# A change to a kernel

A Trainium2 kernel in raw Bass. Each change is traced through the code before it is run; then its result is given, and at the end why.

## The inputs

From the reference program:

~~~python
D_MODEL = 1024
BATCH = 1
SEQ = 256
DEPTH = 2
DEC_BATCH = 1
DEC_SEQ = 32
PAST_LEN = 256
CHUNK = 64
BLOCK = 16
GLA_HEADS = 4
GLA_DK = 48
GLA_DV = 96
GLA_GATE_RANK = 16
GLA_TAU = 16.0
HG_HEADS = 4
HG_DK = 64
HG_DV = 96
RG_WIDTH = 256
RG_BLOCKS = 4
RG_BLOCK_DIM = RG_WIDTH // RG_BLOCKS
RG_CONV = 4
RG_C = 8.0
MIX_WIDTH = GLA_HEADS * GLA_DV + HG_HEADS * HG_DV + RG_WIDTH
MEM_LEN = 256
XA_HEADS = 4
XA_DH = D_MODEL // XA_HEADS
D_FF = 2816
N_EXPERTS = 8
TOP_K = 2
N_DENSE = (DEPTH + 1) // 2
N_MOE = DEPTH // 2
EPS = 1e-6
IN_SIZES = (GLA_HEADS * GLA_DK, GLA_HEADS * GLA_DK, GLA_HEADS * GLA_DV, GLA_HEADS * GLA_DV, GLA_GATE_RANK,
            HG_HEADS * HG_DK, HG_HEADS * HG_DK, HG_HEADS * HG_DV, HG_HEADS * HG_DV,
            RG_WIDTH, RG_WIDTH)
IN_WIDTH = sum(IN_SIZES)
kernel_name = 'hymba_gla_hgrn2_rglru_stream_step'
~~~

The reference program's inputs, by name, type and shape:

~~~text
x_prompt: float32 [1, 256, 1024]
x_sample: float32 [1, 32, 1024]
state_gla: float32 [2, 1, 4, 48, 96]
state_hgrn: float32 [2, 1, 4, 64, 96]
state_rglru: float32 [2, 1, 256]
state_conv: float32 [2, 1, 3, 256]
cache_mem_k: float32 [2, 1, 256, 4, 256]
cache_mem_v: float32 [2, 1, 256, 4, 256]
mem_prompt: float32 [1, 256, 1024]
norm_mix: float32 [2, 1024]
norm_xattn: float32 [2, 1024]
norm_ffn: float32 [2, 1024]
norm_mem: float32 [2, 1024]
norm_final: float32 [1024]
w_in: float32 [2, 1024, 2960]
gla_wa2: float32 [2, 16, 192]
gla_ba: float32 [2, 192]
gla_onorm: float32 [2, 384]
hg_lb: float32 [2, 256]
hg_onorm: float32 [2, 384]
rg_conv_w: float32 [2, 4, 256]
rg_conv_b: float32 [2, 256]
rg_wr: float32 [2, 4, 64, 64]
rg_br: float32 [2, 256]
rg_wi: float32 [2, 4, 64, 64]
rg_bi: float32 [2, 256]
rg_lambda: float32 [2, 256]
w_out: float32 [2, 1024, 1024]
xa_wq: float32 [2, 1024, 1024]
xa_wk: float32 [2, 1024, 1024]
xa_wv: float32 [2, 1024, 1024]
xa_wo: float32 [2, 1024, 1024]
ffd_w1: float32 [1, 1024, 2816]
ffd_w3: float32 [1, 1024, 2816]
ffd_w2: float32 [1, 2816, 1024]
moe_router: float32 [1, 1024, 8]
moe_w1: float32 [1, 8, 1024, 2816]
moe_w3: float32 [1, 8, 1024, 2816]
moe_w2: float32 [1, 8, 2816, 1024]
~~~

## The kernel

This version passes the check below. Parts that the changes do not touch are left out, as marked.

~~~python
from contextlib import ExitStack
import numpy as np
import concourse.bass as bass
from concourse import mybir
F32 = mybir.dt.float32
F32R = mybir.dt.float32r
I32 = mybir.dt.int32
U32 = mybir.dt.uint32
ALU = mybir.AluOpType
ACT = mybir.ActivationFunctionType
AX = mybir.AxisListType
P = 128
D = 1024
KD = D // P
TP, TS = 256, 32
T = TP + TS
TILES = [(0, 128), (128, 128), (256, 32)]
LAYERS = 2
DK_G, DK_H, DV = 48, 64, 96
HEADS = 8
PAIRS = 4
RANK = 16
# ... lines 23 to 26 left out
FT = DFF // P
STEPS = FT // 2
# ... lines 29 to 35 left out
GQ, GK, GV, GR, GA, HQ, HF, HI, HGT, RX, RGT, INW = (
    0, 192, 384, 768, 1152, 1168, 1424, 1680, 2064, 2448, 2704, 2960)
SLOT = 2048
RING = 11
DSLOTS = 3
UNITS_E = 3 * STEPS
SPLITS = 3
def dense_units():
    units = []
    for l in range(LAYERS):
        for key, a, b in (("in", RX, RX + 256), ("in", RGT, RGT + 256), ("in", HF, HF + 256),
                          ("in", GR + 192, GA + RANK), ("in", HQ, HQ + 256),
                          ("in", GV, GV + 192), ("in", GV + 192, GV + 384),
                          ("in", HI, HI + 192), ("in", HI + 192, HI + 384),
                          ("in", GR, GR + 192), ("in", HGT, HGT + 192), ("in", HGT + 192, HGT + 384)):
            units.append((key, l, a, b))
        for key in ("wk", "wv"):
# ... lines 53 to 56 left out
        for key in ("wq", "wo"):
# ... lines 58 to 87 left out
CHUNK_NO = {}
for _i, (_tag, _e) in enumerate(PLAN):
    CHUNK_NO[_tag, sum(1 for t, _ in PLAN[:_i] if t == _tag)] = _i
def emptied(tag, n):
    i = CHUNK_NO[tag, n]
    return sum(1 for _, e in PLAN[:i + 1] if e == PLAN[i][1])
def layer_program(nc, x_prompt, x_sample, state_gla, state_hgrn, state_rglru, state_conv, cache_mem_k, cache_mem_v,
# ... lines 95 to 99 left out
    units = dense_units()
    at = {}
    rows_y = nc.dram_tensor("moe_rows", [2 * T + C, D], F32, kind="Internal").ap()
    with ExitStack() as ctx:
# ... lines 104 to 106 left out
        def over(name, shape, offset, dt=F32R):
            return nc.alloc_sbuf_tensor_at(name, shape, dt, offset=offset)
        def sem(name):
            return ctx.enter_context(nc.semaphore(name))
        def view(base, off, *dims):
            n = int(np.prod(dims))
            flat = base[:, off:off + n]
            if len(dims) == 1:
                return flat
            names = " ".join("abcd"[i] for i in range(len(dims)))
            return flat.rearrange(f"p ({names}) -> p {names}", **{"abcd"[i]: dims[i] for i in range(1, len(dims))})
        ring = sb("ring", [P, RING * SLOT])
        xT = sb("xT", [P, KD, T])
        hT = sb("hT", [P, KD, T])
        memT = sb("memT", [P, KD, MEM])
        wqk = sb("wqk", [P, 2, KD, 256])
        kp = sb("kp", [P, 2, D])
        vp = sb("vp", [P, 2, D])
# ... lines 125 to 142 left out
        sq = sb("sq", [P, KD, T])
        more_rounds = sb("more_rounds", [1, 1], I32)
        zrow = sb("zrow", [P, P])
        ps = ctx.enter_context(nc.psum_tensor("ps", [P, 8, 512], F32))
        UP = DSLOTS * SLOT
# ... lines 148 to 160 left out
        kts = view(ring, UP + 2048, KD, MEM)
        qx = view(ring, UP + 4096, KD, T)
        ks = view(ring, UP + 6912, 2, D)
        vs = view(ring, UP + 8960, 2, D)
# ... lines 165 to 172 stand in the diff
        v_tok = view(low, 0, 3, HEADS * DV)
        o_t = view(low, 2304, HEADS, T)
        a_comp = view(low, 2304, 2, 3, 4, CH)
        kd_tok = view(low, 2304 + 768, 3, 512)
        gate = view(low, 4608, HEADS, T)
# ... lines 178 to 218 left out
        ox_hi = over("ox_hi", [P, KD, T], at["low"] + 4 * 2304)
        ox_lo = over("ox_lo", [P, KD, T], at["hT"])
        ff_hi = over("ff_hi", [P, FT, T], at["ring"] + 4 * UP)
        ff_lo = over("ff_lo", [P, FT, T], at["ring"] + 4 * (UP + FT * T))
# ... lines 223 to 229 stand in the diff
        selT = over("selT", [P, T], at["low"] + 4 * 7256)
        y_hi = over("y_hi", [P, D], at["low"] + 4 * 3072)
        y_lo = over("y_lo", [P, D], at["low"] + 4 * 4096)
        acc01 = over("acc01", [P, 2, D], at["sq"], F32)
# ... lines 234 to 240 left out
        unit_in = [sem(f"unit_in{i}") for i in range(DSLOTS)]
# ... lines 242 to 247 left out
        wqk_in = sem("wqk_in")
# ... lines 249 to 253 left out
        chunk_ready = sem("chunk_ready")
# ... lines 255 to 268 left out
        normed = sem("normed")
# ... lines 270 to 328 left out
        selT_ready = sem("selT_ready")
        ring_free = sem("ring_free")
# ... lines 331 to 336 stand in the diff
        h1_silu = sem("h1_silu")
        ff_hi_done = sem("ff_hi_done")
        ff_split = sem("ff_split")
        w2_half = sem("w2_half")
        kv_stored = sem("kv_stored")
# ... lines 342 to 361 left out
        for key, l, a, b in units:
# ... lines 363 to 380 left out
            else:
                unit_last.append(CHUNK_NO["dn", a])
        landed, total = [], [0] * DSLOTS
        for n, (key, l, a, b) in enumerate(units):
            total[n % DSLOTS] += 32 if key == "out" else 16
# ... lines 386 to 392 stand in the diff
        NORMED = {0: 0, 3: KD, 5: 2 * KD, 6: 3 * KD}
        def unit_used(eng, n):
            key, l, a, b = units[n]
            if key == "w2" and b == 0:
# ... lines 397 to 406 stand in the diff
            if kind == 2:
                return 3 * s + 6 if s < STEPS - 2 else s + 2 * STEPS
            return (2 * s if s < 2 else 3 * s - 2) + kind
        of_unit = {unit_of(kind, s): (kind, s) for s in range(STEPS) for kind in range(3)}
# ... lines 411 to 415 left out
        def _(sp):
# ... lines 417 to 421 left out
            for n, (key, l, a, b) in enumerate(units):
                if n == 2:
                    sp.dma_start(mtok[:, :, :], mem_prompt[0].rearrange("(t p) d -> p t d", p=P)).then_inc(mem_in, 16)
                if (key, l, a) in qk_of:
                    if l:
                        sp.wait_ge(chunk_ready, CHUNK_NO["k", 2 * l - 1] + 1)
                    else:
                        sp.wait_ge(zeroed, 2)
                    for i, off in enumerate((GQ, GK)):
                        for h in range(4):
                            sp.dma_start(wqk[:, i, :, 64 * h:64 * h + DK_G],
                                         w_in[l][:, off + DK_G * h:off + DK_G * (h + 1)].rearrange(
                                             by_feature, p=P)).then_inc(wqk_in, 16)
# ... lines 435 to 437 left out
                if key == "out":
                    sp.dma_start(slot(n, 10, P)[0:DV, 0:8, :],
                                 w_out[l][0:HEADS * DV, a:b].rearrange("(k p) n -> p k n", p=DV)).then_inc(arrived, 16)
                    sp.dma_start(slot(n, 10, P)[:, 8:10, :],
                                 w_out[l][HEADS * DV:, a:b].rearrange(by_feature, p=P)).then_inc(arrived, 16)
# ... lines 443 to 446 left out
                else:
                    sp.dma_start(slot(n, KD, b - a),
                                 mats[key][l][:, a:b].rearrange(by_feature, p=P)).then_inc(arrived, 16)
            def load(it, e, u, first=False):
                kind, s = of_unit[u]
                if u >= RING or not first:
                    sp.wait_ge(lo_done, it * UNITS_E + u - RING + 1)
                elif moe_slot(u) < DSLOTS:
                    sp.wait_ge(chunk_ready, DENSE_LAST)
# ... lines 456 to 469 left out
            sp.wait_ge(chunk_ready, CHUNK_NO["xt", 5] + 1)
            sp.dma_start(gain[:, :], norm_final.rearrange("(o d) -> o d", o=1).to_broadcast([P, D])).then_inc(gain_in, 16)
# ... lines 472 to 484 left out
        def _(pool):
# ... lines 486 to 490 left out
            def sum_tiles(i, moves={}):
                for k in range(1, KD - 1):
# ... lines 493 to 497 left out
                    pool.tensor_tensor(sq[:, 0, :], sq[:, 0, :], sq[:, k, :], ALU.add).then_inc(sq_summed, 1)
# ... lines 499 to 519 left out
            for l in range(LAYERS):
                if l:
# ... lines 522 to 524 left out
                    pool.wait_ge(chunk_ready, CHUNK_NO["wo", 8 * l - 1] + 1)
# ... lines 526 to 529 left out
                for h in range(4):
                    r0 = 64 * (h % 2)
                    pool.dma_start(s_init[r0:r0 + DK_G, h // 2, :], state_gla[l, 0, h]).then_inc(layer_in, 16)
# ... lines 533 to 539 stand in the diff
                pool.wait_ge(act_emptied, emptied("kv", 16 * l + 7))
                pool.dma_start(mem_k_p[l, 0].rearrange("(t p) h d -> p t (h d)", p=P), kp[:, :, :]).then_inc(kv_stored, 16)
                def store_values():
                    pool.wait_ge(act_emptied, emptied("kv", 16 * l + 15))
                    pool.dma_start(mem_v_p[l, 0].rearrange("(t p) h d -> p t (h d)", p=P), vp[:, :, :]).then_inc(kv_stored, 16)
# ... lines 545 to 557 left out
            pool.wait_ge(chunk_ready, DENSE_LAST)
# ... lines 559 to 589 left out
            pool.wait_ge(kv_stored, 16 * 2 * LAYERS)
        @block.tensor
        def _(pe):
            state = {"c": 0, "u": 0, "m": 0}
            def mm(out, lhsT, rhs, first, last):
                return nc.tensor.matmul(out, lhsT, rhs, start=first, stop=last)
            def open_bank(tag):
                c = state["c"]
                assert PLAN[c][0] == tag, (c, PLAN[c], tag)
                if c >= 4:
                    who = PLAN[c - 4][1]
                    n = sum(1 for _, e in PLAN[:c - 3] if e == who)
                    pe.wait_ge(act_emptied if who == "A" else dve_emptied, n)
                return c % 4
            def close_bank(ins):
                ins.then_inc(chunk_ready, 1)
                state["c"] += 1
            def next_unit(*dims):
                n = state["u"]
# ... lines 609 to 628 stand in the diff
                return mm(out, xl, wh, False, last)
            def project_split(tag, w, m0, act_hi, act_lo, wait_tile=None):
                b = open_bank(tag)
                for k in range(KD):
                    if wait_tile is not None:
# ... lines 634 to 639 stand in the diff
            def project_tokens(tag, w, width, act, t0, rows):
                b = open_bank(tag)
                for k in range(KD):
                    last = mm(ps[0:rows, b, 0:width], act[:, k, t0:t0 + rows], w[:, k, 0:width], k == 0, k == KD - 1)
# ... lines 644 to 699 left out
            def turn_h(n):
# ... lines 701 to 703 left out
                b_ = open_bank("htok")
                for j_ in range(4):
                    last_ = nc.tensor.transpose(ps[0:rows_, b_, P * j_:P * j_ + P], xg[:, 4 * g_ + j_, t0_:t0_ + rows_],
                                                ident[:, :])
# ... lines 708 to 726 stand in the diff
                        for g in range(2):
                            b = open_bank("mem")
# ... lines 729 to 731 left out
                            close_bank(last)
                pe.wait_ge(u_ready, l + 1)
                pe.wait_ge(layer_in, 16 * (9 + 16 * (l + 1)))
                for i in range(2):
# ... lines 736 to 756 stand in the diff
                    last = mm(ps[:, 4 + j, 0:T], wa2[:, l, P * j:P * j + P], gaT[0:RANK, :], True, True)
                last.then_inc(gla_pre, 1)
                values()
                pe.wait_ge(act_emptied, emptied("hq", 2 * l + 1))
# ... lines 761 to 774 left out
                if l:
                    pe.wait_ge(stored, 16 * 16 * l)
                    pe.wait_ge(kv_stored, 16 * 2 * l)
# ... lines 778 to 987 left out
            def expert(it, last_one):
# ... lines 989 to 1000 left out
                def turn(s):
                    pe.wait_ge(act_ready, it * STEPS + s + 1)
                    if s:
                        pe.wait_ge(a_split, it * STEPS + s)
# ... lines 1005 to 1008 left out
                def down(s):
                    if s == 0:
                        pe.wait_ge(y_scaled, it + 1)
                    pe.wait_ge(a_split, it * STEPS + s + 1)
# ... lines 1013 to 1053 left out
        def _(act):
# ... lines 1055 to 1059 left out
            def take(tag):
# ... lines 1061 to 1064 left out
                act.wait_ge(chunk_ready, c + 1)
                st["c"] += 1
                return c % 4
            def f(out, in_, func, **kw):
                return nc.scalar.activation(out, in_, func, **kw)
# ... lines 1070 to 1081 stand in the diff
                    unit_hi(before.get(d, 0))
                    wait_tile(d)
                    if i in SPLIT_NORM:
                        f(h_hi[:, d, :], xT[:, d, :], ACT.Copy, scale=par[:, gains + d:gains + d + 1]
                          ).then_inc(h_hi_done, 1)
                    f(sq[:, d, :], xT[:, d, :], ACT.Square).then_inc(squares_ready, 1)
# ... lines 1088 to 1111 left out
            act.dma_start(stage2[0:8, 0:DV], gla_onorm.rearrange("l (h v) -> (l h) v", v=DV)).then_inc(params_in, 16)
            act.dma_start(stage2[8:16, 0:DV], hg_onorm.rearrange("l (h v) -> (l h) v", v=DV)).then_inc(params_in, 16)
            for par_ in range(2):
                act.dma_start(stage2[16:20, 64 * par_:64 * par_ + DK_G],
# ... lines 1116 to 1123 stand in the diff
                    f(drv[:, 36:40], drv[:, 36:40], ACT.Exp, scale=-1.0).then_inc(sp_exp, 1)
                for j in range(2):
                    b = take("rx")
                    if l:
# ... lines 1128 to 1142 stand in the diff
                    for t in range(2):
                        link(f(msq[:, :], mtok[:, t, :], ACT.Square, accum_out=drv[:, v_ms + t:v_ms + t + 1]))
                    link(f(drv[:, v_ms:v_ms + 2], drv[:, v_ms:v_ms + 2], ACT.Ln, scale=1.0 / D, bias=epsc[:, 0:1]))
                    link(f(drv[:, v_ms:v_ms + 2], drv[:, v_ms:v_ms + 2], ACT.Exp, scale=-0.5))
                    for t in range(2):
                        link(f(mtok[:, t, :], mtok[:, t, :], ACT.Copy, scale=drv[:, v_ms + t:v_ms + t + 1]))
                    act.sem_inc(mem_normed, 1)
# ... lines 1150 to 1155 stand in the diff
                            b = take("mem")
                            f(memT[:, 4 * g:4 * g + 4, P * t:P * t + P],
                              ps[:, b, :].rearrange("p (j m) -> p j m", m=P), ACT.Copy).then_inc(act_emptied, 1)
# ... lines 1159 to 1165 left out
                f(gaT[0:RANK, :], ps[0:RANK, b, 0:T], ACT.Copy).then_inc(act_emptied, 1)
                def gate_copy(h):
                    b_ = take("gate")
                    f(gate[0:DV, h, :], ps[0:DV, b_, 0:T], ACT.Copy).then_inc(act_emptied, 1)
# ... lines 1170 to 1176 left out
                def value_copy(n):
                    for t, (t0, rows) in enumerate(TILES):
                        b_ = take("v")
                        f(v_tok[0:rows, t, 192 * n:192 * n + 192], ps[0:rows, b_, 0:192], ACT.Copy).then_inc(act_emptied, 1)
                def kv_copy(j0, n):
                    for j in range(j0, j0 + n):
# ... lines 1183 to 1185 left out
                        f(dst[:, j % 2, o:o + 256], ps[:, b_, 0:256], ACT.Copy).then_inc(act_emptied, 1)
# ... lines 1187 to 1205 left out
                act.wait_ge(beta2_ready, l + 1)
                link(f(tn[:, :, :], tn[:, :, :], ACT.Ln))
# ... lines 1208 to 1224 stand in the diff
                act.wait_ge(chunk_ready, CHUNK_NO["gate", 8 * l + 7] + 1)
                unit_hi()
                act.wait_ge(kdec_ready, l + 1)
                f(e_t[:, :, :], b_t[:, :, :], ACT.Exp).then_inc(e_exp, 1)
                if l:
                    act.wait_ge(kv_stored, 16 * 2 * l)
# ... lines 1231 to 1236 left out
                for t, (t0, rows) in enumerate(TILES):
                    b = take("kdt")
                    f(kd_tok[0:rows, t, :], ps[0:rows, b, :], ACT.Copy).then_inc(act_emptied, 1)
# ... lines 1240 to 1249 left out
                f(gate[0:DV, :, :], gate[0:DV, :, :], ACT.Silu).then_inc(gate_silu, 1)
                kv_copy(10, 2)
                nc.scalar.preload_act_table_set("natural_log_exp_and_others")
                for h in range(HEADS):
# ... lines 1254 to 1259 left out
                    f(osq[0:DV, h, :], ps[0:DV, 4 + h % 4, 0:T], ACT.Square).then_inc(osq_ready, 1)
                    f(o_t[0:DV, h, :], ps[0:DV, 4 + h % 4, 0:T], ACT.Copy).then_inc(o_taken, 1)
                for h in range(HEADS):
# ... lines 1263 to 1265 left out
                    f(osq[0:DV, h, :], ps[0:DV, b, 0:T], ACT.Ln, scale=1.0 / DV, bias=epsc[0:DV, 0:1]).then_inc(act_emptied, 1)
                    act.wait_ge(act_emptied, emptied("oss", 8 * l + h))
                    f(osq[0:DV, h, :], osq[0:DV, h, :], ACT.Exp, scale=-0.5).then_inc(ors_ready, 1)
# ... lines 1269 to 1280 left out
                def turn_copy(t):
                    t0, rows = TILES[t]
                    for g in range(2):
                        b_ = take("pt")
                        f(pt[:, 4 * g:4 * g + 4, t0:t0 + rows],
                          ps[:, b_, :].rearrange("p (j m) -> p j m", m=P)[:, :, 0:rows], ACT.Copy).then_inc(act_emptied, 1)
# ... lines 1287 to 1291 left out
                for d in range(KD):
                    c = CHUNK_NO["ox", 8 * l + d]
                    act.wait_ge(chunk_ready, c + 1)
                    f(ox_hi[:, d, :], ps[:, c % 4, 0:T], ACT.Copy).then_inc(h_hi_done, 1)
                if l == 0:
                    norm(2, added("wo", 0), {2: 1, 4: 1, 6: 1, 8: 1}, c_ff)
                if l == 0:
                    for step in range(STEPS):
# ... lines 1300 to 1303 left out
                        for i in (2 * step, 2 * step + 1):
                            act.wait_ge(dve_emptied, emptied("h3", i))
                            f(ff_hi[:, i, :], prod[:, i % 2, :], ACT.Copy).then_inc(ff_hi_done, 1)
            def htok_copy(n):
# ... lines 1308 to 1312 left out
                f(htok[0:rows, t, 512 * g:512 * g + 512], ps[0:rows, b_, :], ACT.Copy).then_inc(act_emptied, 1)
            nc.scalar.preload_act_table_set("natural_log_exp_and_others")
            act.wait_ge(kv_stored, 16 * 2 * LAYERS)
            for d in range(KD):
# ... lines 1317 to 1322 left out
                f(xg[:, d, :], xT[:, d, :], ACT.Copy, scale=par[:, gains:gains + 1]).then_inc(xg_ready, 1)
                f(sq[:, d, :], xT[:, d, :], ACT.Square).then_inc(squares_ready, 1)
# ... lines 1325 to 1332 left out
            f(rs_tok[:, 0:2], ps[:, 4, 0:2], ACT.Copy).then_inc(rs_copied, 1)
            f(rs_tok[0:TS, 2:3], ps[0:TS, 4, 2:3], ACT.Copy).then_inc(rs_copied, 1)
            act.wait_ge(rs_copied, 2)
            act.wait_ge(act_emptied, emptied("htok", 5))
            for t, (t0, rows) in enumerate(TILES):
                f(htok[0:rows, t, :], htok[0:rows, t, :], ACT.Copy, scale=rs_tok[0:rows, t:t + 1]).then_inc(htok_ready, 1)
            def gather_hi(n):
                act.wait_ge(gathered, n)
                f(hg_hi[:, 0:5, :], ps[:, 5, 0:5 * C].rearrange("p (j m) -> p j m", m=C), ACT.Copy)
                f(hg_hi[:, 5:8, :], ps[:, 7, 0:3 * C].rearrange("p (j m) -> p j m", m=C), ACT.Copy).then_inc(hg_hi_done, 1)
            def weight_hi(it, u):
                act.wait_ge(moe_in[moe_slot(u)], it * (16 * UNITS_E // RING) + 16 * (u // RING + 1))
                act.wait_ge(w_used, it * UNITS_E + u + 1)
                f(view(w_hi, (u % SPLITS) * SLOT, SLOT), view(ring, moe_slot(u) * SLOT, SLOT),
                  ACT.Copy).then_inc(hi_done, 1)
            def expert(it, last_one):
# ... lines 1349 to 1351 left out
                def act_hi(s):
                    act.wait_ge(a_turned, it * STEPS + s + 1)
                    f(a_hi[:, s % 2, :, :], ps[:, 4, 0:2 * C].rearrange("p (j m) -> p j m", m=C),
                      ACT.Copy).then_inc(a_hi_done, 1)
# ... lines 1356 to 1360 left out
                if last_one:
                    act.wait_ge(sel_turned, 1)
                    f(selT[0:C, :], ps[0:C, 6, 0:T], ACT.Copy).then_inc(selT_ready, 1)
# ... lines 1364 to 1382 left out
            def x_copy(t):
                rows = TILES[t][1]
                for g in range(2):
                    b_ = take("xt")
                    if t == 2:
                        act.wait_ge(chunk_ready, CHUNK_NO["xt", 5] + 1)
                    f(acc[t][:, 512 * g:512 * g + 512], ps[0:rows, b_, :], ACT.Copy).then_inc(act_emptied, 1)
# ... lines 1390 to 1405 left out
            for half in range(2):
                f(y_hi[0:C, 512 * half:512 * half + 512], ps[0:C, 2 + half, :], ACT.Copy).then_inc(y_hi_done, 1)
# ... lines 1408 to 1416 left out
        def _(dve):
# ... lines 1418 to 1423 left out
            def take(tag):
# ... lines 1425 to 1428 left out
                dve.wait_ge(chunk_ready, c + 1)
                st["c"] += 1
                return c % 4
# ... lines 1432 to 1442 stand in the diff
                    dve.wait_ge(h_hi_done, H_BASE[i] + k + 1)
                    V.scalar_tensor_tensor(out=low_tile[:, k, :], in0=xT[:, k, :], scalar=par[:, gains + k:gains + k + 1],
                                           in1=h_hi[:, k, :].bitcast(F32), op0=ALU.mult, op1=ALU.subtract
                                           ).then_inc(h_split, 1)
                for d in range(KD):
                    unit_lo(before.get(d, 0))
                    b_ = take(tag)
                    if scaled:
                        link(V.tensor_tensor(prod[:, d % 2, :], ps[:, b_, 0:T], rstd[:, :], ALU.mult))
                        V.tensor_tensor(xT[:, d, :], xT[:, d, :], prod[:, d % 2, :], ALU.add).then_inc(dve_emptied, 1)
                    else:
                        V.tensor_tensor(xT[:, d, :], xT[:, d, :], ps[:, b_, 0:T], ALU.add).then_inc(dve_emptied, 1)
                    if split and d:
                        low_part(d - 1)
                if split:
                    low_part(KD - 1)
                unit_lo(before.get(KD, 0))
            def norm(i, gains):
                dve.wait_ge(rstd_ready, i + 1)
# ... lines 1462 to 1467 stand in the diff
            for t, (t0, rows) in enumerate(TILES):
# ... lines 1469 to 1477 left out
            b = take("par")
# ... lines 1479 to 1485 stand in the diff
                    link(V.tensor_tensor(drv[:, 40:42], lb[:, 0:2], lb[:, 2:4], ALU.max))
                    link(V.tensor_tensor(drv[:, 32:34], lb[:, 0:2], drv[:, 40:42], ALU.subtract))
                    link(V.tensor_tensor(drv[:, 34:36], lb[:, 2:4], drv[:, 40:42], ALU.subtract))
                    link(V.tensor_scalar(drv[:, 40:44], lam, -1.0, None, ALU.mult))
# ... lines 1490 to 1495 stand in the diff
                    m_f = view(low, 256, CH)
# ... lines 1497 to 1523 left out
                    link(V.tensor_scalar(p_c, p_c, 2.0, None, ALU.mult))
# ... lines 1525 to 1530 stand in the diff
                dve.wait_ge(act_emptied, emptied("rx", 2 * l + 1))
# ... lines 1532 to 1547 left out
                dve.wait_ge(dve_step, st["s"])
                V.sem_inc(u_ready, 1)
# ... lines 1550 to 1555 stand in the diff
                    V.tensor_scalar(k_t[:, 2 + j, :], e_t[:, 2 + j, :], drv[:, v_kA + c_:v_kA + c_ + 1],
                                    drv[:, v_kB + c_:v_kB + c_ + 1], ALU.mult, ALU.add)
# ... lines 1558 to 1563 stand in the diff
                    ins = V.tensor_scalar(memg[:, k, :], memT[:, k, :], par[:, c_mem + 8 * l + k:c_mem + 8 * l + k + 1],
                                          None, ALU.mult)
# ... lines 1566 to 1588 left out
                def level_e(i):
# ... lines 1590 to 1594 left out
                    V.tensor_tensor(ev[:, :, h:2 * h], bv[:, :, h:2 * h], mid, ALU.subtract).then_inc(e_ready, 1)
# ... lines 1596 to 1640 left out
                level_take(1)
                for i in range(1, 5):
# ... lines 1643 to 1648 stand in the diff
                                        ALU.subtract).then_inc(e_ready, 1)
                        unit_lo(2)
                    if i == 3:
                        dve.wait_ge(mg_hi_done, l + 1)
                        V.tensor_tensor(mg_lo[:, :, :], memg[:, :, :], mg_hi[:, :, :].bitcast(F32),
                                        ALU.subtract).then_inc(mg_split, 1)
# ... lines 1655 to 1678 left out
                for h in range(HEADS):
                    col = 4 * l + h if h < 4 else 8 + 4 * l + h - 4
                    dve.wait_ge(o_taken, 8 * l + h + 1)
                    V.scalar_tensor_tensor(out=o_t[0:DV, h, :], in0=o_t[0:DV, h, :], scalar=par2[0:DV, col:col + 1],
                                           in1=gate[0:DV, h, :], op0=ALU.mult, op1=ALU.mult).then_inc(dve_step, 1)
                    st["s"] += 1
                for h in range(HEADS):
                    dve.wait_ge(dve_step, done + h + 1)
                    dve.wait_ge(ors_ready, 8 * l + h + 1)
                    V.tensor_tensor(o_t[0:DV, h, :], o_t[0:DV, h, :], osq[0:DV, h, :], ALU.mult).then_inc(mix_ready, 1)
# ... lines 1689 to 1703 left out
                def maxima(t, g):
# ... lines 1705 to 1707 left out
                    m0 = 2 * g
# ... lines 1709 to 1743 left out
                if l == 0:
                    for step in range(STEPS):
# ... lines 1746 to 1756 left out
                        unit_lo()
                        for i in (2 * step, 2 * step + 1):
# ... lines 1759 to 1765 stand in the diff
            V.memset(cols[:, 6:9], 0.0)
            V.memset(rs_tok[:, :], 0.0).then_inc(htok_zero, 1)
# ... lines 1768 to 1813 left out
            def gather_lo(n):
# ... lines 1815 to 1817 left out
                V.tensor_tensor(hg_lo[:, 5:8, :], ps[:, 7, 0:3 * C].rearrange("p (j m) -> p j m", m=C),
                                hg_hi[:, 5:8, :].bitcast(F32), ALU.subtract).then_inc(hg_ready, 1)
# ... lines 1820 to 1822 left out
            def weight_lo(it, u):
                dve.wait_ge(hi_done, it * UNITS_E + u + 1)
                off = (u % SPLITS) * SLOT
                V.tensor_tensor(view(w_lo, off, SLOT), view(ring, moe_slot(u) * SLOT, SLOT),
                                view(w_hi, off, SLOT).bitcast(F32), ALU.subtract).then_inc(lo_done, 1)
            def expert(it, last_one):
                def multiply(s):
                    dve.wait_ge(silu_ready, it * STEPS + s + 1)
                    V.tensor_tensor(a_tok[0:C, s % 2, :], sil[0:C, s % 2, :], ps[0:C, s % 2, 256:512],
                                    ALU.mult).then_inc(act_ready, 1)
                def act_lo(s):
                    dve.wait_ge(a_hi_done, it * STEPS + s + 1)
                    V.tensor_tensor(a_lo[:, s % 2, :, :], ps[:, 4, 0:2 * C].rearrange("p (j m) -> p j m", m=C),
                                    a_hi[:, s % 2, :, :].bitcast(F32), ALU.subtract).then_inc(a_split, 1)
# ... lines 1837 to 1871 left out
            def add_back(i, t):
# ... lines 1873 to 1876 left out
                ins = V.scalar_tensor_tensor(out=acc[t], in0=y_in[0:rows, t, :], scalar=cols[0:rows, 9 - 3 * i + t:10 - 3 * i + t],
# ... lines 1878 to 1925 left out
def kernel(**inputs):
# ... lines 1927 to 1932 left out
    for name in _INS:
        a = _np.ascontiguousarray(inputs[name])
        arrays[f"in_{name}_dram"] = a
        args.append(nc.dram_tensor(f"in_{name}_dram", a.shape, _mybir.dt.from_np(a.dtype), kind="ExternalInput").ap())
    for i, shape in enumerate(_OUTS):
        args.append(nc.dram_tensor(f"out_{i}_dram", shape, _mybir.dt.float32, kind="ExternalOutput").ap())
# ... lines 1939 to 1941 left out
~~~

## The check

Each version is built for the chip and then run in the instruction-level simulator with its race detector on. The run must end, and the outputs must be finite and agree with the reference within bounds. A version can fail by a data race, a semaphore race, a deadlock, NaN or inf, wrong values, a read of memory that it has not written, or a refusal by the build. The simulator fills memory that was never written with NaN and refuses most reads of bytes that still belong to an earlier tile.

## Change 1, to the kernel above

~~~diff
--- before.py
+++ after.py
@@ -165,8 +165,8 @@
         pt = view(ring, UP + 11008, 8, T)
         prob = view(ring, UP + 13312, 3, 4, MEM)
         xtok = view(ring, UP, 3, D)
-        mtok = view(ring, UP + 6912, 2, D)
-        msq = view(ring, UP + 8960, D)
+        mtok = view(ring, UP + 9984, 2, D)
+        msq = view(ring, UP + 12032, D)
         stage = view(ring, UP + 6144, P)
         stage2 = view(ring, UP + 6272, P)
         prod = view(ring, UP + 12672, 2, T)
@@ -223,7 +223,11 @@
         dw_hi = [over("dw_hi0", [P, SLOT], at["low"] + 4 * 4608), over("dw_hi1", [P, SLOT], at["low"] + 4 * 7488)]
         mg_hi = over("mg_hi", [P, KD, MEM], at["low"] + 4 * 7488)
         mg_lo = over("mg_lo", [P, KD, MEM], at["ring"] + 4 * (UP + 13056))
-        kvw_hi = [over("kvw_hi0", [P, SLOT], at["sq"]), over("kvw_hi1", [P, SLOT], at["hT"])]
+        kvw_hi = [over("kvw_hi0", [P, SLOT], at["hT"]), over("kvw_hi1", [P, SLOT], at["sq"])]
+        inw_hi = [over("inw_hi0", [P, SLOT], at["kp"]), over("inw_hi1", [P, SLOT], at["vp"])]
+        in_hi = over("in_hi", [P, KD, T], at["sq"])
+        in_lo = over("in_lo", [P, KD, T], at["ring"] + 4 * (UP + 6912))
+        wqk_lo = over("wqk_lo", [P, 2 * SLOT], at["wqk"])
         dw_lo = over("dw_lo", [P, DSLOTS * SLOT], at["ring"])
         w_hi = over("w_hi", [P, SPLITS * SLOT], at["hT"])
         w_lo = over("w_lo", [P, SPLITS * SLOT], at["hT"] + 4 * SPLITS * SLOT)
@@ -331,6 +335,8 @@
         dw_hi_done = sem("dw_hi_done")
         dw_split = sem("dw_split")
         h_hi_done = sem("h_hi_done")
+        in_hi_done = sem("in_hi_done")
+        in_split = sem("in_split")
         mg_hi_done = sem("mg_hi_done")
         mg_split = sem("mg_split")
         h_split = sem("h_split")
@@ -386,7 +392,21 @@
             landed.append(total[n % DSLOTS])
         DENSE_LAST = CHUNK_NO["wo", 8 * LAYERS - 1] + 1
         ATT_LAST = CHUNK_NO["ox", 8 * LAYERS - 1] + 1
-        SPLIT_UNITS = [n for n, unit in enumerate(units) if unit[0] != "in" and unit[0] != "out"]
+        def is_split(key, l, a, b):
+            return key != "out" and not (key == "in" and (GV <= a < GR or HI <= a < HGT))
+        SEQ = []
+        for n, unit in enumerate(units):
+            if is_split(*unit):
+                SEQ.append(n)
+            if unit[0] == "in" and unit[2] == RGT:
+                SEQ += [("qk", unit[1], 0), ("qk", unit[1], 1)]
+        KINDS = []
+        for entry in SEQ:
+            key = "in" if isinstance(entry, tuple) else units[entry][0]
+            KINDS.append({"in": "in", "wk": "kv", "wv": "kv", "out": "out"}.get(key, "dw"))
+        NTH = [KINDS[:m].count(kind) for m, kind in enumerate(KINDS)]
+        PLACE_BEFORE = [next((p for p in range(m) if KINDS[p] == kind and NTH[p] == NTH[m] - 2), None)
+                        for m, kind in enumerate(KINDS)]
         H_BASE = {1: 0, 2: 2 * KD, 4: 3 * KD}
         SPLIT_NORM = {1: 0, 2: KD, 4: 2 * KD}
         POOLED = [1, 2, 3, 4, 5]
@@ -397,10 +417,27 @@
                 eng.wait_ge(w2_half, a + 1)
             else:
                 eng.wait_ge(chunk_ready, unit_last[n] + 1)
-        def hi_place(n, m):
-            return (kvw_hi if units[n][0] in ("wk", "wv") else dw_hi)[m % 2]
-        def unit_words(n):
-            return STEPS * P if units[n][0] == "w2" else SLOT
+        def split_used(eng, m):
+            if isinstance(SEQ[m], tuple):
+                _, l, i = SEQ[m]
+                eng.wait_ge(chunk_ready, CHUNK_NO["qk"[i], 2 * l + 1] + 1)
+            else:
+                unit_used(eng, SEQ[m])
+        def hi_place(m):
+            return {"in": inw_hi, "kv": kvw_hi, "dw": dw_hi}[KINDS[m]][NTH[m] % 2]
+        def split_words(m):
+            if isinstance(SEQ[m], tuple):
+                return SLOT
+            key, l, a, b = units[SEQ[m]]
+            return STEPS * P if key == "w2" else KD * (b - a) if key == "in" else SLOT
+        def split_source(m):
+            if isinstance(SEQ[m], tuple):
+                return wqk[:, SEQ[m][2], :, :].rearrange("p k n -> p (k n)")
+            return slot(SEQ[m], split_words(m))
+        def lo_place(m):
+            if isinstance(SEQ[m], tuple):
+                return view(wqk_lo, SLOT * SEQ[m][2], SLOT)
+            return view(dw_lo, (SEQ[m] % DSLOTS) * SLOT, split_words(m))
         def slot(n, *dims):
             return view(ring, (n % DSLOTS) * SLOT, *dims)
         def unit_of(kind, s):
@@ -533,7 +570,7 @@
                     pool.dma_start(s_init[r0:r0 + DK_H, 2 + h // 2, :], state_hgrn[l, 0, h]).then_inc(layer_in, 16)
                 if l:
                     sum_tiles(3 * l)
-                pool.wait_ge(chunk_ready, CHUNK_NO[("dn", 7) if l else ("mem", 3)] + 1)
+                pool.wait_ge(chunk_ready, CHUNK_NO["gate", 8 * l + 7] + 1)
                 link(pool.memset(a_full[:, :, :, :, :], 0.0))
                 link(pool.memset(s_all[:, 0, :, :], 0.0))
                 pool.sem_inc(work_zeroed, 1)
@@ -609,20 +646,14 @@
                 state["u"] += 1
                 pe.wait_ge(unit_in[n % DSLOTS], landed[n])
                 return slot(n, *dims)
-            def project(tag, w, m0, m, rhs, n, fresh=None):
-                b = open_bank(tag)
-                for k in range(KD):
-                    if fresh is not None:
-                        pe.wait_ge(normed, NORMED[fresh] + k + 1)
-                    last = mm(ps[0:m, b, 0:n], w[:, k, m0:m0 + m], rhs[:, k, 0:n], k == 0, k == KD - 1)
-                close_bank(last)
             def next_split_unit(*dims):
-                n, m = state["u"], state["m"]
-                assert SPLIT_UNITS[m] == n
-                state["u"] += 1
+                m = state["m"]
+                if not isinstance(SEQ[m], tuple):
+                    assert SEQ[m] == state["u"]
+                    state["u"] += 1
                 state["m"] += 1
                 pe.wait_ge(dw_split, m + 1)
-                return view(hi_place(n, m), 0, *dims), view(dw_lo, (n % DSLOTS) * SLOT, *dims)
+                return view(hi_place(m), 0, *dims), lo_place(m).rearrange("p (a b) -> p a b", b=dims[1])
             def split_mm(out, xh, xl, wh, wl, first, last):
                 mm(out, xh, wh, first, False)
                 mm(out, xh, wl, False, False)
@@ -634,6 +665,14 @@
                         wait_tile(k)
                     last = split_mm(ps[:, b, 0:T], w[0][:, k, m0:m0 + P], w[1][:, k, m0:m0 + P],
                                     act_hi[:, k, :], act_lo[:, k, :], k == 0, k == KD - 1)
+                close_bank(last)
+            def project(tag, w, m0, m, fresh=None):
+                b = open_bank(tag)
+                for k in range(KD):
+                    if fresh is not None:
+                        pe.wait_ge(in_split, KD * fresh + k + 1)
+                    last = split_mm(ps[0:m, b, 0:T], w[0][:, k, m0:m0 + m], w[1][:, k, m0:m0 + m],
+                                    in_hi[:, k, :], in_lo[:, k, :], k == 0, k == KD - 1)
                 close_bank(last)
             def norm_tile(i):
                 return lambda k: pe.wait_ge(h_split, SPLIT_NORM[i] + k + 1)
@@ -708,19 +747,19 @@
                 close_bank(last_)
             for l in range(LAYERS):
                 sum_squares(3 * l)
-                w = next_unit(KD, 256)
+                w = next_split_unit(KD, 256)
                 for j in range(2):
-                    project("rx", w, P * j, P, hT, T, 3 * l if j == 0 else None)
-                w = next_unit(KD, 256)
+                    project("rx", w, P * j, P, l if j == 0 else None)
+                w = next_split_unit(KD, 256)
                 for j in range(2):
-                    project("rgt", w, P * j, P, hT, T)
-                pe.wait_ge(wqk_in, 128 * (l + 1))
-                for i, tag in enumerate("qk"):
+                    project("rgt", w, P * j, P)
+                for tag in "qk":
+                    w = next_split_unit(KD, 256)
                     for j in range(2):
-                        project(tag, wqk[:, i], P * j, P, hT, T)
-                w = next_unit(KD, 256)
+                        project(tag, w, P * j, P)
+                w = next_split_unit(KD, 256)
                 for j in range(2):
-                    project("hf", w, P * j, P, hT, T)
+                    project("hf", w, P * j, P)
                 if l == 0:
                     pe.wait_ge(mem_normed, 1)
                     for t in range(2):
@@ -736,21 +775,21 @@
                     for j in range(2):
                         last = mm(ps[:, 4 + 2 * i + j, 0:T], wri[:, i, j, :], u_t[:, j, :], True, True)
                 last.then_inc(ri_ready, 1)
-                w = next_unit(KD, 208)
-                project("ga", w, 192, RANK, hT, T)
+                w = next_split_unit(KD, 208)
+                project("ga", w, 192, RANK)
                 for j in range(2):
-                    project("gate", w, DV * j, DV, hT, T)
-                w = next_unit(KD, 256)
+                    project("gate", w, DV * j, DV)
+                w = next_split_unit(KD, 256)
                 for j in range(2):
-                    project("hq", w, P * j, P, hT, T)
+                    project("hq", w, P * j, P)
                 def values():
                     w_ = next_unit(KD, 192)
                     for t0, rows in TILES:
                         project_tokens("v", w_, 192, hT, t0, rows)
                 def gates():
-                    w_ = next_unit(KD, 192)
+                    w_ = next_split_unit(KD, 192)
                     for j in range(2):
-                        project("gate", w_, DV * j, DV, hT, T)
+                        project("gate", w_, DV * j, DV)
                 pe.wait_ge(ri_used, l + 1)
                 pe.wait_ge(act_emptied, emptied("ga", l))
                 for j in range(2):
@@ -1070,12 +1109,14 @@
             def unit_hi(count=1):
                 for _ in range(count):
                     m = st["m"]
-                    n = SPLIT_UNITS[m]
                     st["m"] += 1
-                    act.wait_ge(unit_in[n % DSLOTS], landed[n])
-                    if m >= 2:
-                        unit_used(act, SPLIT_UNITS[m - 2])
-                    f(view(hi_place(n, m), 0, unit_words(n)), slot(n, unit_words(n)), ACT.Copy).then_inc(dw_hi_done, 1)
+                    if isinstance(SEQ[m], tuple):
+                        act.wait_ge(wqk_in, 128 * (SEQ[m][1] + 1))
+                    else:
+                        act.wait_ge(unit_in[SEQ[m] % DSLOTS], landed[SEQ[m]])
+                    if PLACE_BEFORE[m] is not None:
+                        split_used(act, PLACE_BEFORE[m])
+                    f(view(hi_place(m), 0, split_words(m)), split_source(m), ACT.Copy).then_inc(dw_hi_done, 1)
             def norm(i, wait_tile, before={}, gains=None):
                 nc.scalar.preload_act_table_set("natural_log_exp_and_others")
                 for d in range(KD):
@@ -1116,8 +1157,16 @@
                                gla_ba.rearrange("l (g two k) -> (l g) two k", two=2, k=DK_G)[:, par_, :]
                                ).then_inc(params_in, 16)
             for l in range(LAYERS):
+                if l:
+                    act.wait_ge(kv_stored, 16 * 2 * l)
+                else:
+                    unit_hi()
                 norm(3 * l, added("dn", 0) if l else lambda d: act.wait_ge(resid_done, 1),
-                     {d: 2 for d in range(KD - 1)} if l else {})
+                     {d: 2 if d < KD - 1 else 1 for d in range(KD)} if l else {})
+                for k in range(KD):
+                    act.wait_ge(normed, NORMED[3 * l] + k + 1)
+                    f(in_hi[:, k, :], hT[:, k, :], ACT.Copy).then_inc(in_hi_done, 1)
+                unit_hi()
                 if l == 0:
                     act.wait_ge(drv_ready, 2)
                     f(drv[:, 32:36], drv[:, 32:36], ACT.Exp).then_inc(lb_exp, 1)
@@ -1128,15 +1177,19 @@
                         act.wait_ge(qdec_ready, l)
                     f(xc[:, j, 3:3 + TP], ps[:, b, 0:TP], ACT.Copy)
                     f(xc[:, j, 6 + TP:6 + TP + TS], ps[:, b, TP:T], ACT.Copy).then_inc(act_emptied, 1)
+                unit_hi()
                 for j in range(2):
                     b = take("rgt")
                     f(gb[:, j, :], ps[:, b, 0:T], ACT.Gelu_apprx_tanh).then_inc(act_emptied, 1)
+                unit_hi()
                 for j in range(2):
                     b = take("q")
                     f(q_t[:, j, :], ps[:, b, 0:T], ACT.Copy, scale=float(DK_G) ** -0.5).then_inc(act_emptied, 1)
+                unit_hi()
                 for j in range(2):
                     b = take("k")
                     f(k_t[:, j, :], ps[:, b, 0:T], ACT.Copy).then_inc(act_emptied, 1)
+                unit_hi()
                 if l == 0:
                     act.wait_ge(mem_in, 16)
                     act.wait_ge(drv_ready, 1)
@@ -1150,6 +1203,7 @@
                 for j in range(2):
                     b = take("hf")
                     f(e_t[:, 2 + j, :], ps[:, b, 0:T], ACT.Tanh, scale=0.5).then_inc(act_emptied, 1)
+                unit_hi()
                 if l == 0:
                     for t in range(2):
                         for g in range(2):
@@ -1208,17 +1262,21 @@
                 f(tn[:, :, :], tn[:, :, :], ACT.Exp, scale=0.5).then_inc(beta_ready, 1)
                 value_copy(2)
                 level_exp(1)
+                unit_hi()
                 value_copy(3)
                 level_exp(2)
+                unit_hi()
                 gate_copy(0)
                 gate_copy(1)
                 level_exp(3)
+                unit_hi()
                 gate_copy(4)
                 gate_copy(5)
                 level_exp(4)
                 act.wait_ge(memg_ready, l + 1)
                 f(mg_hi[:, :, :], memg[:, :, :], ACT.Copy).then_inc(mg_hi_done, 1)
                 gate_copy(6)
+                act.wait_ge(chunk_ready, CHUNK_NO["v", 12 * l + 11] + 1)
                 unit_hi()
                 gate_copy(7)
                 level_exp(5)
@@ -1432,11 +1490,10 @@
             def unit_lo(count=1):
                 for _ in range(count):
                     m = st["m"]
-                    n = SPLIT_UNITS[m]
                     st["m"] += 1
                     dve.wait_ge(dw_hi_done, m + 1)
-                    V.tensor_tensor(view(dw_lo, (n % DSLOTS) * SLOT, unit_words(n)), slot(n, unit_words(n)),
-                                    view(hi_place(n, m), 0, unit_words(n)).bitcast(F32), ALU.subtract).then_inc(dw_split, 1)
+                    V.tensor_tensor(lo_place(m), split_source(m), view(hi_place(m), 0, split_words(m)).bitcast(F32),
+                                    ALU.subtract).then_inc(dw_split, 1)
             def add_residual(tag, before={}, split=None, scaled=False):
                 def low_part(k):
                     i, gains, low_tile = split
@@ -1462,6 +1519,11 @@
                 for k in range(KD):
                     V.scalar_tensor_tensor(out=hT[:, k, :], in0=xT[:, k, :], scalar=par[:, gains + k:gains + k + 1],
                                            in1=rstd[:, :], op0=ALU.mult, op1=ALU.mult).then_inc(normed, 1)
+            def norm_lo(l):
+                for k in range(KD):
+                    dve.wait_ge(in_hi_done, KD * l + k + 1)
+                    V.tensor_tensor(in_lo[:, k, :], hT[:, k, :], in_hi[:, k, :].bitcast(F32), ALU.subtract
+                                    ).then_inc(in_split, 1)
             V.memset(stage2[:, :], 0.0).then_inc(zeroed, 1)
             V.memset(epsc[:, :], EPS).then_inc(drv_ready, 1)
             V.memset(wqk[:, :, :, :], 0.0).then_inc(zeroed, 1)
@@ -1479,7 +1541,11 @@
             link(V.tensor_copy(par2[:, :], ps[:, b, 0:20]))
             V.sem_inc(dve_emptied, 1)
             for l in range(LAYERS):
+                if l == 0:
+                    unit_lo()
                 norm(3 * l, c_mix + 8 * l)
+                norm_lo(l)
+                unit_lo()
                 if l == 0:
                     lb = par[:, c_lb:c_lb + 4]
                     lam = par[:, c_lam:c_lam + 4]
@@ -1490,6 +1556,7 @@
                     link(V.tensor_tensor(drv[:, 36:40], lam, drv[:, 40:44], ALU.max))
                     link(V.tensor_scalar(drv[:, 44:48], drv[:, 40:44], 0.0, None, ALU.max))
                     V.sem_inc(drv_ready, 1)
+                    unit_lo()
                     dve.wait_ge(const_ok, 2)
                     s_i, t_i = view(low, 0, CH).bitcast(I32), view(low, 64, CH).bitcast(I32)
                     x_i, g_f = view(low, 128, CH).bitcast(I32), view(low, 192, CH)
@@ -1525,6 +1592,7 @@
                     link(V.tensor_tensor(p_c, p_c, drv[:, 44:48], ALU.add))
                     link(V.tensor_scalar(drv[:, v_sp:v_sp + 4], p_c, -4.0, None, ALU.mult))
                     link(V.tensor_scalar(drv[:, v_br:v_br + 8], par[:, c_br:c_br + 8], 0.5, None, ALU.mult))
+                unit_lo(1 if l == 0 else 2)
                 V.memset(xc[:, :, 0:3], 0.0)
                 link(V.tensor_copy(xc[:, :, 3 + TP:6 + TP],
                                    par[:, c_c0 + 6 * l:c_c0 + 6 * l + 6].rearrange("p (j k) -> p k j", k=2)))
@@ -1550,6 +1618,7 @@
                 for g, x0 in enumerate((TP, 3 + TP + TS)):
                     V.tensor_copy(small[:, 8 + 12 * g + 6 * l:14 + 12 * g + 6 * l].rearrange("p (j k) -> p k j", k=2),
                                   xc[:, :, x0:x0 + 3])
+                unit_lo(2)
                 dve.wait_ge(act_emptied, emptied("hf", 2 * l + 1))
                 for j in range(2):
                     c_ = 2 * l + j
@@ -1558,6 +1627,7 @@
                     link(V.tensor_scalar(ql_t[:, 2 + j, :], e_t[:, 2 + j, :], drv[:, v_kB + c_:v_kB + c_ + 1],
                                          drv[:, v_fb + c_:v_fb + c_ + 1], ALU.mult, ALU.add))
                 V.tensor_scalar(ql_t[:, 2:4, :], ql_t[:, 2:4, :], 1e-19, None, ALU.max).then_inc(hgf_ready, 1)
+                unit_lo()
                 if l == 0:
                     dve.wait_ge(act_emptied, emptied("mem", 3))
                 for k in range(KD):
@@ -1643,6 +1713,7 @@
                     level_qk(i)
                     if i < 4:
                         level_e(i + 1)
+                        unit_lo()
                     else:
                         bv, ev = blocks(b_t, CH), blocks(e_t, CH)
                         V.tensor_tensor(ev[:, :, :], bv[:, :, CH - 1:CH].to_broadcast([P, PAIRS * NCH, CH]), bv[:, :, :],
@@ -1759,7 +1830,7 @@
                             dve.wait_ge(ff_hi_done, i + 1)
                             V.tensor_tensor(ff_lo[:, i, :], prod[:, i % 2, :], ff_hi[:, i, :].bitcast(F32),
                                             ALU.subtract).then_inc(ff_split, 1)
-                    add_residual("dn", {d: 2 for d in range(KD - 1)}, scaled=True)
+                    add_residual("dn", {d: 2 if d < KD - 1 else 1 for d in range(KD)}, scaled=True)
             V.memset(htok[:, 2, :], 0.0).then_inc(htok_zero, 1)
             dve.wait_ge(lgT_ready, 1)
             V.tensor_copy(lgT[0:NE, :], ps[0:NE, 6, 0:T]).then_inc(lgT_copied, 1)
~~~

### Trace

1. The diff in order:
   - `mtok` and `msq` move to UP+9984 and UP+12032.
   - `kvw_hi` swaps its two homes. New overlays are `inw_hi` (kp, vp), `in_hi` (sq), `in_lo` (UP+6912) and `wqk_lo` (on wqk).
   - New semaphores are `in_hi_done` and `in_split`.
   - `SEQ`, `KINDS`, `NTH` and `PLACE_BEFORE` replace `SPLIT_UNITS`, and the helpers go by m.
   - The pool memset of `a_full`/`s_all` waits for gate chunk 7.
   - PE: `project` becomes three-term and reads `in_hi`/`in_lo`.
   - ACT gains `kv_stored` at l=1, the `in_hi` copies, ten `unit_hi` calls per layer and a wait for v 11.
   - DVE gains `norm_lo` and the matching `unit_lo` calls. The dn map gets a 15th unit.

2. Extents in words past UP. `mtok` takes 9984..12032, `msq` 12032..13056, `in_lo` 6912..9216 (8*288=2304) and `mg_lo` 13056..15104. Hence `in_lo` and `mtok` are disjoint, and `msq` ends where `mg_lo` starts. `prod` (12672..13248) crosses `msq`, but the printed uses of `prod` are the FFN steps and the scaled residual, after the memory norm of layer 0. At l=1 `in_lo` covers part of `ff_lo` (6336..12672). DVE writes it only after taking dn 7, so PE has finished with `ff_lo`.

3. Does the pool memset destroy `in_lo` or `mtok`? It now waits `CHUNK_NO["gate", 8*l+7]+1`. The last reader of `in_lo` is gate 7, and mem 3 precedes it on PE. That closes the overwrite. Could the later memset deadlock? It would if a waiter on `work_zeroed` stood before gate 7. That waiter is left out. The separate compact `a_comp` suggests the levels write there, but no printed line decides it.

4. SEQ per layer: RX, RGT, q, k, HF, GR+192 (208 wide), HQ, GR, HGT, HGT+192 are the "in" entries, NTH 0..9. Then come eight kv, then dw. Four `in` units, GV, GV+192, HI and HI+192, stay unsplit and use `next_unit`. The largest word count is 8*256=2048, which fits kp and vp (2*1024). The 208 unit has 1664 words, and 1664/208=8 in the `rearrange`.

5. ACT count at l=0: one before norm (RX), one after `in_hi` (RGT), after rx (q), after rgt (k), after q (HF), after k (208), after hf (HQ), then GR, HGT and HGT+192 after levels 1, 2, 3. That is ten. The next `unit_hi`, after `gate_copy(6)`, is wk0. DVE: one before norm, one after `norm_lo`, one after `drv_ready`, one before xc, two after the convolution, one after `hgf_ready`, and three for i=1,2,3. That is also ten, and `unit_lo(2)` at i=4 meets wk0 and wk1. At l=1 RX comes through key 7 of the dn map on both engines, and `unit_lo(2)` takes q and k together. The counts agree.

6. Do these waits form a cycle? m=2: DVE waits for ACT after rx. PE needs `dw_split` 1 and `in_split` for rx, both already issued. ACT's `drv_ready` 2 is raised before that DVE wait. m=5: ACT follows the k copies, which need `dw_split` 4, and DVE gave that before xc. m=6: both follow hf. m=7: DVE is past `level_qk(1)`, ACT past `level_exp(1)`. m=9: ACT needs `level_exp(3)`, whose `level_e(3)` came at i=2. The `mg_hi_done` wait at i=3 needs `level_exp(4)`, whose `level_e(4)` stands just before. The PE placement of levels against gates is left out, but the printed DVE and ACT orders are consistent.

7. The dn boundary. RX of l=1 reuses the slot of the w2 unit three places before, used by dn 6. ACT at d=7 has already passed the residual for tile 6. The SP load follows, so DVE's `unit_lo` at d=7 is released before it takes dn 7, and PE's dn 7 needs only units split at d=6. No cycle.

8. High-part homes. m=2 goes over RX's kp after both rx copies. HF goes over q's home after q, and 208 over k's after k. HGT (NTH 8) goes over HQ, HGT+192 over GR. `split_used` waits for those chunks, and each is already taken. The kv results go into kp and vp only after kv chunks, which follow gate 7 on PE. At l=1 ACT waits `kv_stored` 32, so both stores have read kp and vp.

9. wk0 now lands in hT. The gates no longer read hT, and the v projections end at v 11, which ACT waits for. wk1 lands in sq under the old wait for gate 7, the last reader of `in_hi`. Closed.

10. First dw units: `PLACE_BEFORE` is None at l=0, where formerly m-2 was a wv unit. `dw_hi1` shares low+7488 with `mg_hi`, read by PE until kv 15. Is the order lost? ACT still waits `unit_in` for that wq unit. Its load waits for the unit three places earlier. The dataflow and the `out` entries put that after wv, though the exact list lines are left out. PE consumes units in order, so kv 15 precedes the load. Parity holds: eight kv per layer, and dw starts at 0 as before.

11. `in_hi` over sq: ACT waits `normed`, which follows `rstd_ready` and so the sum of squares by pool and PE. DVE reads hT in `norm_lo` after `in_hi_done`, itself after `normed`. PE's unsplit values read hT after `in_split` 8(l+1), which carries the same chain although the direct `normed` wait is gone. The Trainium skill (DVE page) warns that same-engine read-after-write needs a semaphore, and this round trip supplies one.

12. `wqk_lo` is written in place over wqk, element for element, after ACT's copy. The padding stays 0-0=0, so layer 1's narrower DMAs find zeros. SP reloads after chunk k 1. ACT waits `wqk_in` 128*(l+1): eight DMAs of 16 per layer.

13. Arithmetic: xh*wh + xh*wl + xl*wh is close to fp32. The start flag is on the first term of k=0 and stop on the last of k=7, one bank per chunk. Outputs stay at most 288 columns, inside the 512 fp32 bank limit of the Trainium skill's PSUM page.

14. No printed fault survives. The riskiest new access is `in_lo` in the area that the pool clears, closed by the gate 7 wait. The residual doubt is the unseen `work_zeroed` waiter and unseen overlays of sq. The forecast is a pass, with deadlock as the next possibility.

Verdict before the run: it passes the check (chance of passing: 73 in 100).

### Result

The version read memory that it had not written, or went out of bounds.

~~~text
RuntimeError: Attempt to read data for sbuf tensor wqk (id: 10) accessed memory that's potentially conflicting with
  - wqk_lo_70 (line 108, 
~~~

## Trying a fix

The message names a read of `wqk` (id 10) that meets bytes of `wqk_lo_70`; it is cut after "line 108". The new line `wqk_lo = over("wqk_lo", ...)` puts all low parts over `wqk`. In layer 0 DVE writes 2 * 2048 words there, padding included. The layer 1 DMAs write only 48 of each head's 64 columns through `wqk`, so 16 per head still belong to `wqk_lo` when ACT's `unit_hi` reads 2048 words through `split_source`. Step 12 weighed the zeros but not their owner. A repair has to rewrite the padding through `wqk` after chunk k 1 and before SP reloads. A second DVE memset with its own semaphore does this and leaves the split itself alone. The other printed split sources are loaded whole.

~~~diff
--- before.py
+++ after.py
@@ -338,4 +338,5 @@
         in_hi_done = sem("in_hi_done")
         in_split = sem("in_split")
+        wqk_cleared = sem("wqk_cleared")
         mg_hi_done = sem("mg_hi_done")
         mg_split = sem("mg_split")
@@ -463,4 +464,5 @@
                     if l:
                         sp.wait_ge(chunk_ready, CHUNK_NO["k", 2 * l - 1] + 1)
+                        sp.wait_ge(wqk_cleared, l)
                     else:
                         sp.wait_ge(zeroed, 2)
@@ -1631,4 +1633,6 @@
                 if l == 0:
                     dve.wait_ge(act_emptied, emptied("mem", 3))
+                    dve.wait_ge(chunk_ready, CHUNK_NO["k", 1] + 1)
+                    V.memset(wqk[:, :, :, :], 0.0).then_inc(wqk_cleared, 1)
                 for k in range(KD):
                     ins = V.tensor_scalar(memg[:, k, :], memT[:, k, :], par[:, c_mem + 8 * l + k:c_mem + 8 * l + k + 1],
~~~

The memset writes every byte of `wqk` under its own name after PE has read both low parts, and SP's layer 1 DMAs wait for it. DVE reaches it after mem 3, which needs nothing of layer 1, so no cycle appears. One semaphore is added. The remaining risk is a second fault that the refused read hid: layer 1 of the new order, `in_lo` over old `ff_lo` bytes, or an overlay in left-out lines. A pass is more likely than not. Chance of passing: 76 in 100.

The patched version passed the check.

The run confirms that rewriting the padding through `wqk` removes the refusal, and the later code passes too; the patched version was not run on a chip. It only quiets the check: zeros replace the zeros that 0-0 left. It adds a full memset, and SP's layer 1 reload now also waits for that memset. "puts all low parts over `wqk`" is false: only those of q and k. Nor "has" a repair to rewrite padding: `lo_place` could name bytes elsewhere, if any are free, which the printed lines do not settle.

## Why change 1 failed

The check tracks who last wrote each byte, not only what it holds: most reads through one tensor are refused on bytes last written through another. Before the change nothing wrote over `wqk` under a second name until layer 1 had read it, so the one `V.memset(wqk[:, :, :, :], 0.0)` before the layer loop served both layers. By the code, the padding held 0-0=0 and the accesses were ordered by semaphores, so only the checker objects; no chip run shows it.

The trace in hindsight. Step 12 went wrong. It reached the exact bytes and closed them by value: "The padding stays 0-0=0, so layer 1's narrower DMAs find zeros". The arithmetic is right, but who last wrote the padding was not asked for layer 1.

The printed code showed it. Running the second layer by name, memset, `wqk_lo` write, partial DMA, full read, gives 4*16 = 64 foreign columns of 256 for each of the 8 values of the `KD` index, for q and for k alike.

Step 1 also overcounts: ten `unit_hi` calls stand only in layer 0. Layer 1 makes nine before `wk`, since RX comes through the residual map, as step 5 says. Step 14 ranked deadlock as the next possibility and did not weigh the new alias.

To carry over. When a change writes a second tensor name over a buffer that is zeroed once and reloaded only in part, run the next loop trip by name: the last write of every word read should be under the name that reads it, since this check refuses most reads where it is not, even if the value is right. Words that the second name never wrote need no rewrite.
